# A change to a kernel

A Trainium2 kernel in Tile for eight cores. Each change is traced through the code before it is run; then its result is given, and at the end why.

## The inputs

From the reference program:

~~~python
D_MODEL = 1024
BATCH = 1
SEQ = 256
DEPTH = 2
D_FF = 2816
NSA_HEADS = 8
NSA_GROUPS = 2
NSA_HPG = NSA_HEADS // NSA_GROUPS
NSA_DH = 64
CMP_BLOCK = 32
CMP_STRIDE = 16
CMP_HIDDEN = 256
SEL_BLOCK = 64
SEL_TOPN = 16
WINDOW = 512
Q_BLOCK = 64
GLA_HEADS = 4
GLA_DK = 128
GLA_DV = 256
GLA_RANK = 16
GLA_TAU = 16.0
GLA_CHUNK = 64
REL_BUCKETS = 32
REL_MAX_DIST = 1024
EPS = 1e-6
NEG = -1e30
W_IN_SPLITS = (
    NSA_HEADS * NSA_DH,
    6 * NSA_GROUPS * NSA_DH,
    3 * NSA_HEADS,
    GLA_HEADS * GLA_DK,
    GLA_HEADS * GLA_DK,
    GLA_HEADS * GLA_DV,
    GLA_RANK,
    GLA_HEADS * GLA_DV,
    2 * D_MODEL,
)
D_IN = sum(W_IN_SPLITS)
kernel_name = "hybrid_nsa_gla_macaron_t5bias"
_drawn_inputs = setup_float32
def setup_float32(seed: int = 0) -> dict:
    key = jax.random.key(0)
    ks = jax.random.split(key, 32)
    f32 = jnp.float32
    L, D = DEPTH, D_MODEL
    def w(k, shape, fan_in):
        return jax.random.normal(k, shape, f32) * fan_in ** -0.5
    def gain(k, shape):
        return 1.0 + 0.05 * jax.random.normal(k, shape, f32)
    return {
        "x": jax.random.normal(ks[0], (BATCH, SEQ, D), f32),
        "rel_table": 0.2 * jax.random.normal(ks[1], (REL_BUCKETS, NSA_HEADS), f32),
        "ffn1_norm": gain(ks[2], (L, D)),
        "ffn1_w_gate": w(ks[3], (L, D, D_FF), D),
        "ffn1_w_up": w(ks[4], (L, D, D_FF), D),
        "ffn1_w_down": w(ks[5], (L, D_FF, D), D_FF),
        "mix_norm": gain(ks[6], (L, D)),
        "w_in": w(ks[7], (L, D, D_IN), D),
        "cmp_pos_k": 0.5 * jax.random.normal(ks[8], (L, CMP_BLOCK, NSA_DH), f32),
        "cmp_pos_v": 0.5 * jax.random.normal(ks[9], (L, CMP_BLOCK, NSA_DH), f32),
        "cmp_k_w1": w(ks[10], (L, CMP_BLOCK * NSA_DH, CMP_HIDDEN), CMP_BLOCK * NSA_DH),
        "cmp_k_w2": w(ks[11], (L, CMP_HIDDEN, NSA_DH), CMP_HIDDEN),
        "cmp_v_w1": w(ks[12], (L, CMP_BLOCK * NSA_DH, CMP_HIDDEN), CMP_BLOCK * NSA_DH),
        "cmp_v_w2": w(ks[13], (L, CMP_HIDDEN, NSA_DH), CMP_HIDDEN),
        "gla_a_w2": w(ks[14], (L, GLA_RANK, GLA_HEADS * GLA_DK), GLA_RANK),
        "gla_a_b": 0.1 * jax.random.normal(ks[15], (L, GLA_HEADS * GLA_DK), f32),
        "gla_out_norm": gain(ks[16], (L, GLA_HEADS * GLA_DV)),
        "w_branch_nsa": w(ks[17], (L, NSA_HEADS * NSA_DH, D), NSA_HEADS * NSA_DH),
        "w_branch_gla": w(ks[18], (L, GLA_HEADS * GLA_DV, D), GLA_HEADS * GLA_DV),
        "w_out": w(ks[19], (L, D, D), D),
        "ffn2_norm": gain(ks[20], (L, D)),
        "ffn2_w_gate": w(ks[21], (L, D, D_FF), D),
        "ffn2_w_up": w(ks[22], (L, D, D_FF), D),
        "ffn2_w_down": w(ks[23], (L, D_FF, D), D_FF),
        "final_norm": gain(ks[24], (D,)),
    }
def setup_float32(seed=0):
    import zlib
    import numpy as np
    out = dict(_drawn_inputs(seed))
    spreads = {}
    factors = {'cmp_pos_k': 4.106, 'gla_a_b': 2.979}
    for name, (base, spread) in spreads.items():
        noise = np.random.default_rng([zlib.crc32(name.encode()), seed]).standard_normal(out[name].shape)
        drawn = base * np.exp(spread * noise) if base else spread * noise
        out[name] = __import__('jax').numpy.asarray(drawn.astype(out[name].dtype))
    for name, factor in factors.items():
        out[name] = (out[name] * factor).astype(out[name].dtype)
    return out
def setup_inputs():
    return {k: jnp.asarray(v).astype(jnp.bfloat16) for k, v in setup_float32(0).items()}
~~~

## The kernel

This version passes the check below. Parts that the changes do not touch are left out, as marked.

~~~python
import numpy as np
import ml_dtypes
import concourse.bass as bass
from concourse import mybir
BF = mybir.dt.bfloat16
F32 = mybir.dt.float32
A = mybir.AluOpType
AF = mybir.ActivationFunctionType
AX = mybir.AxisListType.X
NPBF = ml_dtypes.bfloat16
EPS = 1e-6
NEG = -1e30
CLAMP = -40.0
BUCKET_START = [16, 21, 27, 35, 46, 59, 77, 99, 128, 166, 216]
def input_shard_spec():
    a8 = ("core_a", "core_b", "hbm")
    head4 = ("core_a", "core_b")
    quarter = ("core_b", "hbm")
    spec = {
        "x": (None, None, a8),
        "rel_table": (None, a8),
        "ffn1_norm": (None, a8), "mix_norm": (None, a8), "ffn2_norm": (None, a8),
        "final_norm": (a8,), "gla_out_norm": (None, a8),
        "cmp_k_w1": (None, None, quarter), "cmp_v_w1": (None, None, quarter),
        "gla_a_w2": (None, None, head4), "gla_a_b": (None, head4),
        "w_branch_nsa": (None, None, a8), "w_branch_gla": (None, None, a8),
        "w_out": (None, None, a8),
    }
    for f in ("ffn1", "ffn2"):
        spec[f + "_w_gate"] = (None, None, a8)
        spec[f + "_w_up"] = (None, None, a8)
        spec[f + "_w_down"] = (None, a8, None)
    return spec
def _bucket(d):
    if d < 16:
        return d
    return 15 + sum(d >= b for b in BUCKET_START)
def _consts():
    eh = np.zeros((33, 512), np.float32)
    for k in range(512):
        if k < 256:
            eh[_bucket(255 - k), k] = 1.0
        else:
            eh[32, k] = NEG
    sel = np.zeros((8, 64, 8), np.float32)
    for c in range(8):
        sel[c, :, (c // 4) * 4:(c // 4) * 4 + 4] = 1.0
    j = np.arange(128)
    return {
        "eh": eh.astype(NPBF),
        "sel": sel.astype(NPBF),
        "ident": np.eye(128, dtype=np.float32).astype(NPBF),
        "anti": np.eye(128, dtype=np.float32)[::-1].copy().astype(NPBF),
        "tri": (j[:, None] <= j[None, :]).astype(np.float32).astype(NPBF),
        "tval": (np.arange(128)[:, None] >= 31).astype(np.float32).repeat(2, 1).astype(NPBF),
    }
def kernel(tc, ins, outs):
    nc = tc.nc
    V, S, T, P = nc.vector, nc.scalar, nc.tensor, nc.gpsimd
    out = outs[0]
    groups = [list(range(8))]
    S.preload_act_table_set("natural_log_exp_and_others")
    pid = nc.sync.partition_id()
    from contextlib import ExitStack
    with ExitStack() as es:
        cp = es.enter_context(tc.sbuf_pool(name="cp", bufs=1))
        wp2 = es.enter_context(tc.sbuf_pool(name="wp2", bufs=2))
        wp1 = es.enter_context(tc.sbuf_pool(name="wp1", bufs=1))
        wk = es.enter_context(tc.sbuf_pool(name="wk", bufs=2))
        pp = es.enter_context(tc.psum_pool(name="pp", bufs=8))
        dp = es.enter_context(tc.tile_pool(name="dp", bufs=1, space=bass.MemoryType.DRAM))
        cnt = [0]
        def nm(s):
            cnt[0] += 1
            return f"{s}_{cnt[0]}"
        def psum(shape, dt=F32):
            return pp.tile(shape, dt, name=nm("ps"), tag="ps")
        def work(shape, dt, tag):
            return wk.tile(shape, dt, name=nm(tag), tag=tag)
        loads = []
        DEPTH = 3
        def dma(o, i):
            d = nc.sync.dma_start(out=o, in_=i)
            loads.append(d)
            if len(loads) > DEPTH:
                tc.add_manual_dep(d.ins, loads[-1 - DEPTH].ins.name, mybir.DependencyInfo(mybir.DependencyClass.Sync, mybir.DependencyReason.DATA), reason="pace")
            return d
        def dma0(o, i):
            return nc.sync.dma_start(out=o, in_=i)
        xin = cp.tile([128, 2, 128], BF, name="xin")
        dma(xin[:], ins["x"][0].rearrange("(t p) f -> p t f", p=128))
        C = {}
        for k, a in _consts().items():
            if k == "sel":
                tb = nc.inline_tensor(a.reshape(8 * 64, 8), name="c_sel")
                C[k] = cp.tile([64, 8], BF, name="sb_sel")
                dma(C[k][:], tb[bass.ds(pid * 64, 64), :])
            else:
                tb = nc.inline_tensor(a, name="c_" + k)
                C[k] = cp.tile(list(a.shape), BF, name="sb_" + k)
                dma(C[k][:], tb[:, :])
        ident = C["ident"]
        gbf = cp.tile([128, 9], BF, name="gbf")
        for i, k in enumerate(("ffn1_norm", "mix_norm", "ffn2_norm", "gla_out_norm")):
            dma(gbf[:, 2 * i:2 * i + 2], ins[k][:, :].rearrange("l p -> p l"))
        dma(gbf[:, 8:9], ins["final_norm"][:].unsqueeze(1))
        gain = cp.tile([128, 9], F32, name="gain")
        V.tensor_copy(gain[:], gbf[:])
        G_FFN1, G_MIX, G_FFN2, G_GLA, G_FIN = 0, 2, 4, 6, 8
        abbf = cp.tile([128, 2], BF, name="abbf")
        dma(abbf[:], ins["gla_a_b"][:, :].rearrange("l p -> p l"))
        ab = cp.tile([128, 2], F32, name="ab")
        V.tensor_copy(ab[:], abbf[:])
        tval = cp.tile([128, 1], F32, name="tvalf")
        V.tensor_copy(tval[:], C["tval"][:, 0:1])
        ones_bf = cp.tile([128, 128], BF, name="ones_bf")
        V.memset(ones_bf[:], 1.0)
        ones_f = cp.tile([128, 128], F32, name="ones_f")
        V.memset(ones_f[:], 1.0)
        epsc = cp.tile([128, 1], F32, name="epsc")
        V.memset(epsc[:], EPS)
        FW = {}
        def load_ffn(l, f):
            wg = wp2.tile([128, 8, 352], BF, name=nm("wg"), tag="wg")
            wu = wp2.tile([128, 8, 352], BF, name=nm("wu"), tag="wu")
            wd = wp2.tile([128, 3, 1024], BF, name=nm("wd"), tag="wd")
            P.memset(wd[0:32, 2, :], 0.0)
            for t, k in ((wg, "_w_gate"), (wu, "_w_up")):
                src = ins[f + k][l].rearrange("(k p) c -> p k c", p=128)
                for h in range(4):
                    dma(t[:, h * 2:h * 2 + 2, :], src[:, h * 2:h * 2 + 2, :])
            wdr = ins[f + "_w_down"][l]
            for h in range(2):
                dma(wd[:, h, :], wdr[h * 128:h * 128 + 128, :])
            dma(wd[32:128, 2, :], wdr[256:352, :])
            FW[(l, f)] = (wg, wu, wd)
        MW = {}
        def load_mix(l):
            w = {}
            wi = ins["w_in"][l].rearrange("(k p) c -> p k c", p=128)
            def sec(name, width):
                w[name] = wp1.tile([128, 8, width], BF, name=nm(name), tag=name)
                return w[name]
            def col(t, c0, off, n):
                step = 4 if n >= 128 else 8
                for k in range(0, 8, step):
                    dma(t[:, k:k + step, c0:c0 + n], wi[:, k:k + step, off])
            g = pid // 4
            hd = pid // 2
            for name, o in (("wkc", 512), ("wvc", 640)):
                t = sec(name, 128)
                col(t, 0, bass.ds(g * 64 + o, 64), 64)
                P.tensor_copy(t[:, :, 64:128], t[:, :, 0:64])
            t = sec("wlr", 16)
            dma(t[:], wi[:, :, 3352:3368])
            a2 = wp1.tile([16, 128], BF, name=nm("a2"), tag="a2")
            dma(a2[:], ins["gla_a_w2"][l])
            w["a2"] = a2
            pos = wp1.tile([16, 2, 128], BF, name=nm("pos"), tag="pos")
            for i, kv in enumerate(("k", "v")):
                dma(pos[:, i, :], ins[f"cmp_pos_{kv}"][l].rearrange("(m i) d -> m (i d)", i=2))
            w["pos"] = pos
            for kv in ("k", "v"):
                t = wp1.tile([128, 16, 64], BF, name=nm("w1"), tag="w1" + kv)
                src = ins[f"cmp_{kv}_w1"][l].rearrange("(m p) c -> p m c", p=128)
                for h in range(2):
                    dma(t[:, h * 8:h * 8 + 8, :], src[:, h * 8:h * 8 + 8, :])
                w["w1" + kv] = t
            col(sec("wgq", 128), 0, bass.ds(hd * 128 + 1304, 128), 128)
            col(sec("wgk", 128), 0, bass.ds(hd * 128 + 1816, 128), 128)
            t = sec("wq", 128)
            col(t, 0, bass.ds(pid * 64, 64), 64)
            P.tensor_copy(t[:, :, 64:128], t[:, :, 0:64])
            t = sec("wk", 128)
            col(t, 0, bass.ds(g * 64 + 768, 64), 64)
            col(t, 64, bass.ds(g * 64 + 1024, 64), 64)
            t = sec("wn", 387)
            col(t, 128, bass.ds(pid * 128 + 2328, 128), 128)
            col(t, 256, bass.ds(hd * 512 + 2456 - pid * 128, 128), 128)
            col(t, 0, bass.ds(g * 64 + 896, 64), 64)
            col(t, 64, bass.ds(g * 64 + 1152, 64), 64)
            dma(t[:, :, 384:387], wi[:, :, bass.ds(pid * 3 + 1280, 3)])
            for kv in ("k", "v"):
                t = wp1.tile([64, 4, 64], BF, name=nm("w2"), tag="w2" + kv)
                dma(t[:], ins[f"cmp_{kv}_w2"][l].rearrange("(q h) d -> h q d", h=64))
                w["w2" + kv] = t
            t = sec("wrg", 384)
            col(t, 0, bass.ds(pid * 128 + 3368, 128), 128)
            col(t, 128, bass.ds(pid * 128 + 4392, 128), 128)
            col(t, 256, bass.ds(pid * 128 + 5416, 128), 128)
            t = wp1.tile([128, 8, 128], BF, name=nm("wbg"), tag="wbg")
            dma(t[:], ins["w_branch_gla"][l].rearrange("(p k) c -> p k c", k=8))
            w["wbg"] = t
            t = wp1.tile([128, 4, 128], BF, name=nm("wbn"), tag="wbn")
            dma(t[:], ins["w_branch_nsa"][l].rearrange("(p k) c -> p k c", k=4))
            w["wbn"] = t
            t = wp1.tile([128, 8, 128], BF, name=nm("wo"), tag="wo")
            dma(t[:], ins["w_out"][l].rearrange("(p k) c -> p k c", k=8))
            w["wo"] = t
            MW[l] = w
        shared = []
        def rbuf(shape, dt, name):
            t = cp.tile(shape, dt, name=name)
            shared.append(t)
            return t
        NX = 6
        XR = {(i, t): rbuf([128, 8, 128], BF, f"xr{i}_{t}") for i in range(NX + 1) for t in range(2)}
        SR = {(i, t): rbuf([8, 128], F32, f"sr{i}_{t}") for i in range(NX + 1) for t in range(2)}
        DR = {(i, t): rbuf([128, 8, 128], BF, f"dr{i}_{t}") for i in range(4) for t in range(2)}
        HR = {(l, t): rbuf([64, 8, 16], BF, f"hr{l}_{t}") for l in range(2) for t in range(2)}
        OA = {(l, t): rbuf([128, 4, 128], BF, f"oa{l}_{t}") for l in range(2) for t in range(2)}
        OB = {(l, t): rbuf([128, 8, 128], BF, f"ob{l}_{t}") for l in range(2) for t in range(2)}
        YR = {(l, t): rbuf([128, 8, 128], BF, f"yr{l}_{t}") for l in range(2) for t in range(2)}
        nsem = len(shared)
        load_ffn(0, "ffn1")
        xT = [cp.tile([128, 128], F32, name=f"xT{t}") for t in range(2)]
        with tc.collective(replica_groups=groups, shared_outs=[t[:] for t in shared], sems=nsem) as cc:
            semi = [0]
            def bcast(dst, src, pat, rearr=False, **kx):
                sem = cc.sems[semi[0]]
                semi[0] += 1
                kw = {"rearrange": pat} if rearr else {"repeat": pat}
                inc = cc.remote_dma_broadcast_einops(dst, src, remote_sem=sem, **kw, **kx)
                cc.wait_inc(sem, inc, acquire=[dst])
            AG = "R p f -> S p R f"
            A2A = "R p S f -> S p R f"
            def ss_send(i, t):
                sq = work([128, 128], BF, "sq")
                S.activation(sq[:], xT[t][:], AF.Square)
                ps = psum([128, 512])
                T.matmul(ps[0:1, 0:128], ones_bf[:, 0:1], sq[:], start=True, stop=True)
                ssr = work([1, 128], F32, "ssr")
                V.tensor_copy(ssr[:], ps[0:1, 0:128])
                bcast(SR[(i, t)][:], ssr[:], "R p f -> S (R p) f")
            def norm_send(i, t, gcol):
                xg = work([128, 128], BF, "xg")
                V.tensor_scalar(xg[:], xT[t][:], gain[:, gcol:gcol + 1], None, op0=A.mult)
                bcast(XR[(i, t)][:], xg[:], AG)
                ss_send(i, t)
            def rstd_bcast(i, t, col=False):
                ps = psum([128, 512])
                n = 129 if col else 128
                T.matmul(ps[:, 0:128], ones_f[0:8, :], SR[(i, t)][:], start=True, stop=True)
                if col:
                    T.matmul(ps[:, 128:129], SR[(i, t)][:], ones_f[0:8, 0:1], start=True, stop=True)
                ln = work([128, 129], F32, "ln")
                S.activation(ln[:, 0:n], ps[:, 0:n], AF.Ln, bias=epsc[:], scale=1.0 / 1024)
                rb = work([128, 129], F32, "rb")
                S.activation(rb[:, 0:n], ln[:, 0:n], AF.Exp, scale=-0.5)
                return rb
            def bc(ap, n):
                return ap.unsqueeze(1).to_broadcast([ap.shape[0], n, ap.shape[1]])
            def sigm(t_ap, shape, tag):
                e = work(shape, F32, tag + "e")
                cl = work(shape, BF, tag + "c")
                V.tensor_scalar(cl[:], t_ap, CLAMP, None, op0=A.max)
                S.activation(e[:], cl[:], AF.Exp, scale=-1.0)
                S.activation(e[:], e[:], AF.Ln, bias=1.0)
                s = work(shape, BF, tag + "s")
                S.activation(s[:], e[:], AF.Exp, scale=-1.0)
                return s
            FF = {}
            def proj3(dst, w, X):
                for m, c0 in enumerate((0, 128, 224)):
                    for k in range(8):
                        T.matmul(dst[:, m * 128:m * 128 + 128], w[:, k, c0:c0 + 128], X[:, k, :], start=k == 0, stop=k == 7)
            def ffn_gate(l, f, xi, t):
                rb = rstd_bcast(xi, t)
                gp = psum([128, 512])
                proj3(gp, FW[(l, f)][0], XR[(xi, t)])
                tt = work([128, 384], BF, "ft")
                V.tensor_tensor(tt[:].rearrange("p (m f) -> p m f", m=3), gp[:, 0:384].rearrange("p (m f) -> p m f", m=3), bc(rb[:, 0:128], 3), op=A.mult)
                s = sigm(tt[:], [128, 384], "f")
                m_ = work([128, 384], BF, "fm")
                V.tensor_tensor(m_[:], tt[:], s[:], op=A.mult)
                FF[t] = {"rb": rb, "m": m_}
            def ffn_up(l, f, xi, t):
                up = psum([128, 512])
                proj3(up, FW[(l, f)][1], XR[(xi, t)])
                act = work([128, 384], BF, "fa")
                V.tensor_tensor(act[:], up[:, 0:384], FF[t]["m"][:], op=A.mult)
                FF[t]["act"] = act
            def ffn_down(l, f, t, di):
                wd = FW[(l, f)][2]
                act = FF[t]["act"]
                ds = work([128, 8, 128], BF, "fds")
                for h in range(2):
                    dps = psum([128, 512])
                    for f4 in range(4):
                        for kt in range(3):
                            c = (h * 4 + f4) * 128
                            T.matmul(dps[:, f4 * 128:f4 * 128 + 128], wd[:, kt, c:c + 128], act[:, kt * 128:kt * 128 + 128], start=kt == 0, stop=kt == 2)
                    o = ds[:, h * 4:h * 4 + 4, :].rearrange("p a b -> p (a b)")
                    if h == 0:
                        V.tensor_copy(o, dps[:])
                    else:
                        S.activation(o, dps[:], AF.Copy)
                bcast(DR[(di, t)][:], ds[:], A2A, rearr=True)
            def ffn_sum(t, di):
                ps = psum([128, 512])
                for r in range(8):
                    T.matmul(ps[:, 0:128], ident[:], DR[(di, t)][:, r, :], start=r == 0, stop=r == 7)
                tmp = work([128, 128], F32, "fx")
                V.scalar_tensor_tensor(tmp[:], ps[:, 0:128], 0.5, FF[t]["rb"][:, 0:128], op0=A.mult, op1=A.mult)
                V.tensor_tensor(xT[t][:], xT[t][:], tmp[:], op=A.add)
            def ffn(l, f, xi, di):
                ffn_gate(l, f, xi, 0)
                ffn_up(l, f, xi, 0)
                ffn_gate(l, f, xi, 1)
                ffn_down(l, f, 0, di)
                ffn_up(l, f, xi, 1)
                ffn_down(l, f, 1, di)
            relx = cp.tile([33, 1], BF, name="relx")
            V.memset(relx[32:33, :], 1.0)
            dma(relx[0:32, :], ins["rel_table"][:, :])
            ps = psum([128, 512])
            T.matmul(ps[0:1, :], relx[:], C["eh"][:], start=True, stop=True)
            frow = cp.tile([1, 512], BF, name="frow")
            V.tensor_copy(frow[:], ps[0:1, :])
            fd = dp.tile([1, 512], BF, name="fd")
            dma(fd[:], frow[:])
            HB, HC = [], []
            for t in range(2):
                ns = 128 * (t + 1)
                nb = (7, 15)[t]
                hb = cp.tile([128, ns], BF, name=f"hb{t}")
                hc = cp.tile([128, nb], BF, name=f"hc{t}")
                fa = fd[:]
                off = 255 - 128 * t - 127
                dma(hb[:], bass.AP(fa.tensor, fa.offset + off, [[1, 128], [1, ns]]))
                dma(hc[:], bass.AP(fa.tensor, fa.offset + off + 31, [[1, 128], [16, nb]]))
                HB.append(hb)
                HC.append(hc)
            LS = {}
            def layer_state(l):
                st = {
                    "kT": cp.tile([128, 256], BF, name=f"kT{l}"),
                    "kc2": cp.tile([128, 2, 258], BF, name=f"kc2{l}"),
                    "kcT": cp.tile([64, 16], BF, name=f"kcT{l}"),
                    "hv": cp.tile([64, 8, 16], BF, name=f"hv{l}"),
                    "v": [cp.tile([128, 384], BF, name=f"v{l}_{t}") for t in range(2)],
                    "kA": cp.tile([128, 128], BF, name=f"kA{l}"),
                    "hb": cp.tile([64, 2], F32, name=f"hbias{l}"),
                }
                LS[l] = st
                w = MW[l]
                for i, kv in enumerate(("k", "v")):
                    pt = psum([128, 1024], BF)
                    T.transpose(pt[:, 0:16], w["pos"][:, i, :], ident[0:16, 0:16])
                    p2 = work([128, 16], BF, "pos2")
                    V.tensor_copy(p2[:], pt[:, 0:16])
                    ps = psum([128, 512])
                    for m in range(16):
                        T.matmul(ps[0:64, 0:1], w["w1" + kv][:, m, :], p2[:, m:m + 1], start=m == 0, stop=m == 15)
                    V.tensor_copy(st["hb"][:, i:i + 1], ps[0:64, 0:1])
                return st
            def transposed(X, w, dst, c0, wd=128):
                for k in range(8):
                    T.matmul(dst[0:wd, c0:c0 + 128], w[:, k, :], X[:, k, :], start=k == 0, stop=k == 7)
            MS = {}
            NB = ((7, 0), (8, 7))
            def m_cmp_in(l, xi, t):
# ... lines 363 to 365 left out
                X = XR[(xi, t)]
                rb = rstd_bcast(xi, t, col=True)
                r128 = rb[:, 0:128]
                t0 = t * 128
                ms = MS[(l, t)] = {"r": r128, "rcol": rb[:, 128:129], "X": X, "w": w, "st": st}
                p1 = psum([128, 512])
                transposed(X, w["wkc"], p1, 0)
                transposed(X, w["wvc"], p1, 128)
                c3 = p1[:, 0:256].rearrange("p (a f) -> p a f", a=2)
                V.tensor_tensor(st["kc2"][0:64, :, 1 + t0:129 + t0], c3[0:64], bc(r128[0:64], 2), op=A.mult)
                V.tensor_tensor(st["kc2"][64:128, :, t0:128 + t0], c3[64:128], bc(r128[64:128], 2), op=A.mult)
            def m_cmp_hid(l, t):
                ms = MS[(l, t)]
                st, w = ms["st"], ms["w"]
                nb, c0 = NB[t]
                hp = psum([128, 512])
                for i, kv in enumerate(("k", "v")):
                    for m in range(16):
                        s0 = 1 + 2 * m + 16 * c0
                        T.matmul(hp[0:64, i * 8:i * 8 + nb], w["w1" + kv][:, m, :], st["kc2"][:, i, s0:s0 + 16 * (nb - 1) + 1:16], start=m == 0, stop=m == 15)
                z = work([64, 2, 8], F32, "cz")
                if nb < 8:
                    V.memset(z[:, :, nb:8], 0.0)
                V.tensor_tensor(z[:, :, 0:nb], hp[0:64, 0:16].rearrange("p (a f) -> p a f", a=2)[:, :, 0:nb], st["hb"][:].unsqueeze(2).to_broadcast([64, 2, nb]), op=A.add)
                z2 = z[:].rearrange("p a b -> p (a b)")
                s = sigm(z2, [64, 16], "c")
                hh = work([64, 16], BF, "ch")
                V.tensor_tensor(hh[:], z2, s[:], op=A.mult)
                hs = work([64, 8, 16], BF, "chs")
                V.tensor_tensor(hs[:], bc(hh[:], 8), C["sel"][:].unsqueeze(2).to_broadcast([64, 8, 16]), op=A.mult)
                bcast(HR[(l, t)][:], hs[:], A2A, rearr=True)
            def m_gla_in(l, t):
                ms = MS[(l, t)]
                st, w, X, r128 = ms["st"], ms["w"], ms["X"], ms["r"]
                p3 = psum([128, 512])
                transposed(X, w["wlr"], p3, 256, 16)
                lr = work([16, 128], BF, "lr")
                V.tensor_tensor(lr[:], p3[0:16, 256:384], r128[0:16], op=A.mult)
                transposed(X, w["wgq"], p3, 0)
                transposed(X, w["wgk"], p3, 128)
                gq = work([128, 2, 128], BF, "gq")
                V.tensor_tensor(gq[:], p3[:, 0:256].rearrange("p (a f) -> p a f", a=2), bc(r128, 2), op=A.mult)
                ms.update(lr=lr, gq=gq)
            def m_gla_decay(l, t):
                ms = MS[(l, t)]
                st, w, gq = ms["st"], ms["w"], ms["gq"]
                ap_ = psum([128, 512])
                T.matmul(ap_[:, 0:128], w["a2"][:], ms["lr"][:], start=True, stop=True)
                ax = work([128, 128], F32, "ax")
                S.activation(ax[:], ap_[:, 0:128], AF.Abs, bias=ab[:, l:l + 1])
                mn = work([128, 128], F32, "mn")
                V.tensor_scalar(mn[:], ap_[:, 0:128], ab[:, l:l + 1], 0.0, op0=A.add, op1=A.min)
                S.activation(ax[:], ax[:], AF.Exp, scale=-1.0)
                S.activation(ax[:], ax[:], AF.Ln, bias=1.0)
# ... lines 420 to 439 left out
            def m_gla_core(l, t):
                ms = MS[(l, t)]
                st, eb, qd, ki, km = ms["st"], ms["eb"], ms["qd"], ms["ki"], ms["km"]
                at = psum([128, 512])
                T.matmul(at[:, 0:64], ki[:], qd[:, 0:64], start=True, stop=True)
                T.matmul(at[:, 64:128], ki[:], qd[:, 64:128], start=True, stop=True)
                T.matmul(at[0:64, 256:320], km[:], qd[:, 64:128], start=True, stop=True)
                if t == 1:
                    T.matmul(at[:, 128:192], st["kA"][:], qd[:, 0:64], start=True, stop=True)
                    T.matmul(at[:, 192:256], st["kA"][:], ms["qx"][:], start=True, stop=True)
                ats = work([128, 256], BF, "ats")
                V.tensor_tensor(ats[:, 0:64], at[:, 0:64], C["tri"][:, 0:64], op=A.mult)
                V.tensor_tensor(ats[64:128, 64:128], at[64:128, 64:128], C["tri"][64:128, 64:128], op=A.mult)
                S.activation(ats[0:64, 64:128], at[0:64, 256:320], AF.Copy)
                if t == 1:
                    S.activation(ats[:, 128:256], at[:, 128:256], AF.Copy)
                op = psum([128, 512])
                for half in range(2):
                    vc = slice(128 + half * 128, 256 + half * 128)
                    oc = slice(half * 128, half * 128 + 128)
                    T.matmul(op[:, oc], st["v"][t][:, vc], ats[:, 0:128], start=True, stop=t == 0)
                    if t == 1:
                        T.matmul(op[:, oc], st["v"][0][:, vc], ats[:, 128:256], start=False, stop=True)
                sq = work([128, 256], BF, "gsq")
                S.activation(sq[:], op[:, 0:256], AF.Square)
# ... lines 465 to 481 left out
            def m_qk(l, t):
                ms = MS[(l, t)]
                st, w, X, r128 = ms["st"], ms["w"], ms["X"], ms["r"]
                t0 = t * 128
                p2 = psum([128, 512])
                transposed(X, w["wq"], p2, 0)
                transposed(X, w["wk"], p2, 128)
                qT = work([128, 128], BF, "qT")
                V.scalar_tensor_tensor(qT[:], p2[:, 0:128], 0.125, r128, op0=A.mult, op1=A.mult)
                V.tensor_tensor(st["kT"][:, t0:t0 + 128], p2[:, 128:256], r128, op=A.mult)
                ms["qT"] = qT
            def m_nat(l, t):
                ms = MS[(l, t)]
                st, w, X, rcol = ms["st"], ms["w"], ms["X"], ms["rcol"]
                p4 = psum([128, 512])
                for k in range(8):
                    T.matmul(p4[:, 0:387], X[:, k, :], w["wn"][:, k, :], start=k == 0, stop=k == 7)
                S.activation(st["v"][t][:], p4[:, 0:384], AF.Copy, scale=rcol)
                gt = work([128, 4], F32, "gt")
                V.tensor_scalar(gt[:, 0:3], p4[:, 384:387], rcol, CLAMP, op0=A.mult, op1=A.max)
                S.activation(gt[:, 0:3], gt[:, 0:3], AF.Exp, scale=-1.0)
                V.tensor_scalar(gt[:, 0:3], gt[:, 0:3], 1.0, None, op0=A.add)
                ms["gt"] = gt
# ... lines 505 to 532 left out
            def m_cmp_score(l, t):
                ms = MS[(l, t)]
                st, w = ms["st"], ms["w"]
                nb, c0 = NB[t]
                nbt = c0 + nb
                hr = HR[(l, t)]
                V.tensor_copy(st["hv"][:, :, c0:c0 + nb], hr[:, :, 8:8 + nb])
                kp = psum([128, 512])
                for r in range(8):
                    T.matmul(kp[0:64, 0:nb], w["w2k"][:, r % 4, :], hr[:, r, 0:nb], start=r == 0, stop=r == 7)
                V.tensor_copy(st["kcT"][:, c0:c0 + nb], kp[0:64, 0:nb])
                for r in range(8):
                    T.matmul(kp[0:nbt, 64:128], st["hv"][:, r, 0:nbt], w["w2v"][:, r % 4, :], start=r == 0, stop=r == 7)
# ... lines 546 to 548 left out
            def m_cmp_soft(l, t):
                ms = MS[(l, t)]
                st = ms["st"]
                nb, c0 = NB[t]
                nbt = c0 + nb
                cps = psum([128, 512])
                T.matmul(cps[:, 0:nbt], ms["qT"][0:64, :], st["kcT"][:, 0:nbt], start=True, stop=False)
                T.matmul(cps[:, 0:nbt], C["anti"][:], HC[t][:], start=False, stop=True)
                mx, sm, pr, gt = ms["mx"], ms["sm"], ms["pr"], ms["gt"]
                V.reduce_max(mx[:, 2:3], cps[:, 0:nbt], axis=AX, negate=True)
                pc = work([128, 16], BF, "pc")
                S.activation(pc[:, 0:nbt], cps[:, 0:nbt], AF.Exp, bias=mx[:, 2:3], accum_out=sm[:, 2:3])
# ... lines 561 to 563 left out
                if t == 0:
                    V.tensor_tensor(sc[:, 0:1], sc[:, 0:1], tval[:], op=A.mult)
                V.tensor_scalar(pc[:, 0:nbt], pc[:, 0:nbt], sc[:, 0:1], None, op0=A.mult)
                ms["pc"] = pc
            def m_tok_T(l, t):
                ms = MS[(l, t)]
                ns, nt = 128 * (t + 1), t + 1
                sm, pr, gt = ms["sm"], ms["pr"], ms["gt"]
                sc = work([128, 4], F32, "sc2")
# ... lines 573 to 575 left out
                for i in range(2):
                    V.tensor_scalar(pr[:, i, 0:ns], pr[:, i, 0:ns], sc[:, i:i + 1], None, op0=A.mult)
                    for kt in range(nt):
                        j = i * nt + kt
                        T.transpose(tp[:, j * 128:j * 128 + 128], pr[:, i, kt * 128:kt * 128 + 128], ident[:])
                pT = work([128, 512], BF, "pT")
                V.tensor_copy(pT[:, 0:2 * nt * 128], tp[:, 0:2 * nt * 128])
                ms["pT"] = pT
            def m_cmp_T(l, t):
                ms = MS[(l, t)]
                nbt = sum(NB[t])
                tp = psum([128, 1024], BF)
                T.transpose(tp[0:nbt, 0:128], ms["pc"][:, 0:nbt], ident[:])
                pcT = work([16, 128], BF, "pcT")
                V.tensor_copy(pcT[0:nbt, :], tp[0:nbt, 0:128])
                ms["pcT"] = pcT
            def m_pv(l, t):
# ... lines 593 to 597 left out
                for i in range(2):
                    for kt in range(nt):
                        j = i * nt + kt
                        T.matmul(op[0:64, 0:128], st["v"][kt][:, i * 64:i * 64 + 64], pT[:, j * 128:j * 128 + 128], start=j == 0, stop=False)
                T.matmul(op[0:64, 0:128], ms["vc"][0:nbt, :], ms["pcT"][0:nbt, :], start=False, stop=True)
                oa = work([64, 128], BF, "oa")
                V.tensor_copy(oa[:], op[0:64, 0:128])
                bcast(OA[(l, t)][:], oa[:], "R (a k) f -> S (R a) k f", sizes={"k": 4})
            def m_br_gla(l, t):
                ms = MS[(l, t)]
                ps = psum([128, 512])
                for r in range(8):
                    T.matmul(ps[:, 128:256], ms["w"]["wbg"][:, r, :], OB[(l, t)][:, r, :], start=r == 0, stop=r == 7)
                ms["br"] = ps
            def m_br_nsa(l, t):
                ms = MS[(l, t)]
                ps = ms["br"]
                for r in range(4):
                    T.matmul(ps[:, 0:128], ms["w"]["wbn"][:, r, :], OA[(l, t)][:, r, :], start=r == 0, stop=r == 3)
                yt = work([128, 256], F32, "yt")
                V.tensor_tensor(yt[:], ps[:, 0:256], ms["sg"][:, 128:384], op=A.mult)
                y = work([128, 128], BF, "y")
                V.tensor_tensor(y[:], yt[:, 0:128], yt[:, 128:256], op=A.add)
                bcast(YR[(l, t)][:], y[:], "R (a k) f -> S (R a) k f", sizes={"k": 8})
            def m_out(l, t):
                ps = psum([128, 512])
                for r in range(8):
                    T.matmul(ps[:, 0:128], MW[l]["wo"][:, r, :], YR[(l, t)][:, r, :], start=r == 0, stop=r == 7)
                V.tensor_tensor(xT[t][:], xT[t][:], ps[:, 0:128], op=A.add)
            def mix(l, xi):
                m_cmp_in(l, xi, 0)
                m_gla_in(l, 0)
                m_cmp_hid(l, 0)
                m_gla_decay(l, 0)
                m_qk(l, 0)
                m_nat(l, 0)
                m_scores(l, 0)
                m_cmp_in(l, xi, 1)
                m_gla_core(l, 0)
                m_gla_in(l, 1)
                m_gates(l, 0)
                m_cmp_score(l, 0)
                m_cmp_hid(l, 1)
                m_gla_decay(l, 1)
                m_cmp_soft(l, 0)
                m_gla_out(l, 0)
                m_tok_T(l, 0)
                m_qk(l, 1)
                m_cmp_T(l, 0)
                m_pv(l, 0)
                m_nat(l, 1)
                m_scores(l, 1)
                m_gla_core(l, 1)
                m_br_gla(l, 0)
                m_gates(l, 1)
                m_cmp_score(l, 1)
                m_br_nsa(l, 0)
                m_gla_out(l, 1)
                m_cmp_soft(l, 1)
                m_tok_T(l, 1)
                m_cmp_T(l, 1)
                m_pv(l, 1)
                m_out(l, 0)
                norm_send(3 * l + 2, 0, G_FFN2 + l)
                m_br_gla(l, 1)
                m_br_nsa(l, 1)
                m_out(l, 1)
                norm_send(3 * l + 2, 1, G_FFN2 + l)
            es.enter_context(tc.manual_schedule(engines={mybir.EngineType.PE, mybir.EngineType.SP}))
            for t in range(2):
                pt = psum([128, 1024], BF)
                T.transpose(pt[:, 0:128], xin[:, t, :], ident[:])
                V.tensor_copy(xT[t][:], pt[:, 0:128])
                norm_send(0, t, G_FFN1)
            load_mix(0)
            load_ffn(0, "ffn2")
            load_ffn(1, "ffn1")
            for l in range(2):
                ffn(l, "ffn1", 3 * l, 2 * l)
                for t in range(2):
                    ffn_sum(t, 2 * l)
                    norm_send(3 * l + 1, t, G_MIX + l)
                mix(l, 3 * l + 1)
                if l == 0:
                    load_mix(1)
                    load_ffn(1, "ffn2")
                ffn(l, "ffn2", 3 * l + 2, 2 * l + 1)
                for t in range(2):
                    ffn_sum(t, 2 * l + 1)
                    if l == 0:
                        norm_send(3, t, G_FFN1 + 1)
            for t in range(2):
                x = xT[t]
                xg = work([128, 128], BF, "xg")
                V.tensor_scalar(xg[:], x[:], gain[:, G_FIN:G_FIN + 1], None, op0=A.mult)
                pt = psum([128, 1024], BF)
                T.transpose(pt[:, 0:128], xg[:], ident[:])
                xn = work([128, 128], BF, "xn")
                V.tensor_copy(xn[:], pt[:, 0:128])
                bcast(XR[(6, t)][:], xn[:], AG)
                sq = work([128, 128], BF, "sq")
                S.activation(sq[:], x[:], AF.Square)
                ps = psum([128, 512])
                T.matmul(ps[0:1, 0:128], ones_bf[:, 0:1], sq[:], start=True, stop=True)
                ssr = work([1, 128], F32, "ssr")
                V.tensor_copy(ssr[:], ps[0:1, 0:128])
                bcast(SR[(6, t)][:], ssr[:], "R p f -> S (R p) f")
            for t in range(2):
                ps = psum([128, 512])
                T.matmul(ps[:, 0:1], SR[(6, t)][:], ones_f[0:8, 0:1], start=True, stop=True)
                rc = work([128, 1], F32, "rc")
                S.activation(rc[:], ps[:, 0:1], AF.Ln, bias=epsc[:], scale=1.0 / 1024)
                S.activation(rc[:], rc[:], AF.Exp, scale=-0.5)
                fo = work([128, 1024], BF, "fo")
                V.tensor_scalar(fo[:], XR[(6, t)][:].rearrange("p r f -> p (r f)"), rc[:], None, op0=A.mult)
                dma0(out[0, t * 128:t * 128 + 128, :], fo[:])
~~~

## The check

Each version is built for the chip and then run in the instruction-level simulator with its race detector on. The run must end, and the outputs must be finite and agree with the reference within bounds. A version can fail by a data race, a semaphore race, a deadlock, NaN or inf, wrong values, a read of memory that it has not written, or a refusal by the build. The simulator fills memory that was never written with NaN and refuses most reads of bytes that still belong to an earlier tile. Tile gives a tile its slot at its first write; tiles of one tag take their slots in the order in which the code first writes them, while other ready work may be reordered; a deadlock over slots is found when the kernel is built.

## Change 1, to the kernel above

~~~diff
--- before.py
+++ after.py
@@ -78,41 +78,48 @@
         def work(shape, dt, tag):
             return wk.tile(shape, dt, name=nm(tag), tag=tag)
         loads = []
-        DEPTH = 3
-        def dma(o, i):
+        LIMIT = 2.7
+        def dma(o, i, cost=0.73):
             d = nc.sync.dma_start(out=o, in_=i)
-            loads.append(d)
-            if len(loads) > DEPTH:
-                tc.add_manual_dep(d.ins, loads[-1 - DEPTH].ins.name, mybir.DependencyInfo(mybir.DependencyClass.Sync, mybir.DependencyReason.DATA), reason="pace")
+            tot, j = cost, len(loads) - 1
+            while j >= 0 and tot + loads[j][1] <= LIMIT:
+                tot += loads[j][1]
+                j -= 1
+            if j >= 0:
+                tc.add_manual_dep(d.ins, loads[j][0].ins.name, mybir.DependencyInfo(mybir.DependencyClass.Sync, mybir.DependencyReason.DATA), reason="pace")
+            loads.append((d, cost))
             return d
         def dma0(o, i):
             return nc.sync.dma_start(out=o, in_=i)
         xin = cp.tile([128, 2, 128], BF, name="xin")
-        dma(xin[:], ins["x"][0].rearrange("(t p) f -> p t f", p=128))
+        dma(xin[:], ins["x"][0].rearrange("(t p) f -> p t f", p=128), 0.36)
         C = {}
-        for k, a in _consts().items():
+        cin = _consts()
+        def const(k):
+            a = cin[k]
             if k == "sel":
                 tb = nc.inline_tensor(a.reshape(8 * 64, 8), name="c_sel")
                 C[k] = cp.tile([64, 8], BF, name="sb_sel")
-                dma(C[k][:], tb[bass.ds(pid * 64, 64), :])
+                dma(C[k][:], tb[bass.ds(pid * 64, 64), :], 0.05)
             else:
                 tb = nc.inline_tensor(a, name="c_" + k)
                 C[k] = cp.tile(list(a.shape), BF, name="sb_" + k)
-                dma(C[k][:], tb[:, :])
+                dma(C[k][:], tb[:, :], 0.18)
+        const("ident")
         ident = C["ident"]
         gbf = cp.tile([128, 9], BF, name="gbf")
-        for i, k in enumerate(("ffn1_norm", "mix_norm", "ffn2_norm", "gla_out_norm")):
-            dma(gbf[:, 2 * i:2 * i + 2], ins[k][:, :].rearrange("l p -> p l"))
-        dma(gbf[:, 8:9], ins["final_norm"][:].unsqueeze(1))
         gain = cp.tile([128, 9], F32, name="gain")
-        V.tensor_copy(gain[:], gbf[:])
+        ghalf = cp.tile([128, 9], F32, name="ghalf")
         G_FFN1, G_MIX, G_FFN2, G_GLA, G_FIN = 0, 2, 4, 6, 8
         abbf = cp.tile([128, 2], BF, name="abbf")
-        dma(abbf[:], ins["gla_a_b"][:, :].rearrange("l p -> p l"))
         ab = cp.tile([128, 2], F32, name="ab")
-        V.tensor_copy(ab[:], abbf[:])
         tval = cp.tile([128, 1], F32, name="tvalf")
-        V.tensor_copy(tval[:], C["tval"][:, 0:1])
+        for i, k in enumerate(("ffn1_norm", "mix_norm", "ffn2_norm", "gla_out_norm")):
+            dma(gbf[:, 2 * i:2 * i + 2], ins[k][:, :].rearrange("l p -> p l"), 0.11)
+            if i == 0:
+                V.tensor_copy(gain[:, 0:2], gbf[:, 0:2])
+        dma(gbf[:, 8:9], ins["final_norm"][:].unsqueeze(1), 0.06)
+        V.tensor_copy(gain[:, 2:9], gbf[:, 2:9])
         ones_bf = cp.tile([128, 128], BF, name="ones_bf")
         V.memset(ones_bf[:], 1.0)
         ones_f = cp.tile([128, 128], F32, name="ones_f")
@@ -120,19 +127,21 @@
         epsc = cp.tile([128, 1], F32, name="epsc")
         V.memset(epsc[:], EPS)
         FW = {}
+        wdbuf = [cp.tile([128, 3, 1024], BF, name=f"wdb{i}") for i in range(2)]
+        for i in range(2):
+            V.memset(wdbuf[i][0:32, 2, :], 0.0)
         def load_ffn(l, f):
             wg = wp2.tile([128, 8, 352], BF, name=nm("wg"), tag="wg")
             wu = wp2.tile([128, 8, 352], BF, name=nm("wu"), tag="wu")
-            wd = wp2.tile([128, 3, 1024], BF, name=nm("wd"), tag="wd")
-            P.memset(wd[0:32, 2, :], 0.0)
+            wd = wdbuf[len(FW) % 2]
             for t, k in ((wg, "_w_gate"), (wu, "_w_up")):
                 src = ins[f + k][l].rearrange("(k p) c -> p k c", p=128)
                 for h in range(4):
-                    dma(t[:, h * 2:h * 2 + 2, :], src[:, h * 2:h * 2 + 2, :])
+                    dma(t[:, h * 2:h * 2 + 2, :], src[:, h * 2:h * 2 + 2, :], 0.54)
             wdr = ins[f + "_w_down"][l]
             for h in range(2):
-                dma(wd[:, h, :], wdr[h * 128:h * 128 + 128, :])
-            dma(wd[32:128, 2, :], wdr[256:352, :])
+                dma(wd[:, h, :], wdr[h * 128:h * 128 + 128, :], 0.77)
+            dma(wd[32:128, 2, :], wdr[256:352, :], 0.58)
             FW[(l, f)] = (wg, wu, wd)
         MW = {}
         def load_mix(l):
@@ -148,17 +157,15 @@
             g = pid // 4
             hd = pid // 2
             for name, o in (("wkc", 512), ("wvc", 640)):
-                t = sec(name, 128)
-                col(t, 0, bass.ds(g * 64 + o, 64), 64)
-                P.tensor_copy(t[:, :, 64:128], t[:, :, 0:64])
+                col(sec(name, 128), 0, bass.ds(g * 64 + o, 64), 64)
             t = sec("wlr", 16)
-            dma(t[:], wi[:, :, 3352:3368])
+            dma(t[:], wi[:, :, 3352:3368], 0.45)
             a2 = wp1.tile([16, 128], BF, name=nm("a2"), tag="a2")
-            dma(a2[:], ins["gla_a_w2"][l])
+            dma(a2[:], ins["gla_a_w2"][l], 0.03)
             w["a2"] = a2
             pos = wp1.tile([16, 2, 128], BF, name=nm("pos"), tag="pos")
             for i, kv in enumerate(("k", "v")):
-                dma(pos[:, i, :], ins[f"cmp_pos_{kv}"][l].rearrange("(m i) d -> m (i d)", i=2))
+                dma(pos[:, i, :], ins[f"cmp_pos_{kv}"][l].rearrange("(m i) d -> m (i d)", i=2), 0.03)
             w["pos"] = pos
             for kv in ("k", "v"):
                 t = wp1.tile([128, 16, 64], BF, name=nm("w1"), tag="w1" + kv)
@@ -168,9 +175,7 @@
                 w["w1" + kv] = t
             col(sec("wgq", 128), 0, bass.ds(hd * 128 + 1304, 128), 128)
             col(sec("wgk", 128), 0, bass.ds(hd * 128 + 1816, 128), 128)
-            t = sec("wq", 128)
-            col(t, 0, bass.ds(pid * 64, 64), 64)
-            P.tensor_copy(t[:, :, 64:128], t[:, :, 0:64])
+            col(sec("wq", 128), 0, bass.ds(pid * 64, 64), 64)
             t = sec("wk", 128)
             col(t, 0, bass.ds(g * 64 + 768, 64), 64)
             col(t, 64, bass.ds(g * 64 + 1024, 64), 64)
@@ -179,10 +184,10 @@
             col(t, 256, bass.ds(hd * 512 + 2456 - pid * 128, 128), 128)
             col(t, 0, bass.ds(g * 64 + 896, 64), 64)
             col(t, 64, bass.ds(g * 64 + 1152, 64), 64)
-            dma(t[:, :, 384:387], wi[:, :, bass.ds(pid * 3 + 1280, 3)])
+            dma(t[:, :, 384:387], wi[:, :, bass.ds(pid * 3 + 1280, 3)], 0.45)
             for kv in ("k", "v"):
                 t = wp1.tile([64, 4, 64], BF, name=nm("w2"), tag="w2" + kv)
-                dma(t[:], ins[f"cmp_{kv}_w2"][l].rearrange("(q h) d -> h q d", h=64))
+                dma(t[:], ins[f"cmp_{kv}_w2"][l].rearrange("(q h) d -> h q d", h=64), 0.18)
                 w["w2" + kv] = t
             t = sec("wrg", 384)
             col(t, 0, bass.ds(pid * 128 + 3368, 128), 128)
@@ -192,12 +197,40 @@
             dma(t[:], ins["w_branch_gla"][l].rearrange("(p k) c -> p k c", k=8))
             w["wbg"] = t
             t = wp1.tile([128, 4, 128], BF, name=nm("wbn"), tag="wbn")
-            dma(t[:], ins["w_branch_nsa"][l].rearrange("(p k) c -> p k c", k=4))
+            dma(t[:], ins["w_branch_nsa"][l].rearrange("(p k) c -> p k c", k=4), 0.4)
             w["wbn"] = t
             t = wp1.tile([128, 8, 128], BF, name=nm("wo"), tag="wo")
             dma(t[:], ins["w_out"][l].rearrange("(p k) c -> p k c", k=8))
             w["wo"] = t
             MW[l] = w
+        relx = cp.tile([33, 1], BF, name="relx")
+        HB, HC = [], []
+        def bias_load():
+            for k in ("eh", "anti", "tri", "tval", "sel"):
+                const(k)
+            V.memset(relx[32:33, :], 1.0)
+            dma(relx[0:32, :], ins["rel_table"][:, :], 0.02)
+            dma(abbf[:], ins["gla_a_b"][:, :].rearrange("l p -> p l"), 0.11)
+            V.tensor_copy(ab[:], abbf[:])
+            V.tensor_copy(tval[:], C["tval"][:, 0:1])
+        def bias_build():
+            ps = psum([128, 512])
+            T.matmul(ps[0:1, :], relx[:], C["eh"][:], start=True, stop=True)
+            frow = cp.tile([1, 512], BF, name="frow")
+            V.tensor_copy(frow[:], ps[0:1, :])
+            fd = dp.tile([1, 512], BF, name="fd")
+            dma0(fd[:], frow[:])
+            for t in range(2):
+                ns = 128 * (t + 1)
+                nb = (7, 15)[t]
+                hb = cp.tile([128, ns], BF, name=f"hb{t}")
+                hc = cp.tile([128, nb], BF, name=f"hc{t}")
+                fa = fd[:]
+                off = 255 - 128 * t - 127
+                dma0(hb[:], bass.AP(fa.tensor, fa.offset + off, [[1, 128], [1, ns]]))
+                dma0(hc[:], bass.AP(fa.tensor, fa.offset + off + 31, [[1, 128], [16, nb]]))
+                HB.append(hb)
+                HC.append(hc)
         shared = []
         def rbuf(shape, dt, name):
             t = cp.tile(shape, dt, name=name)
@@ -212,7 +245,9 @@
         OB = {(l, t): rbuf([128, 8, 128], BF, f"ob{l}_{t}") for l in range(2) for t in range(2)}
         YR = {(l, t): rbuf([128, 8, 128], BF, f"yr{l}_{t}") for l in range(2) for t in range(2)}
         nsem = len(shared)
+        es.enter_context(tc.manual_schedule(engines={mybir.EngineType.PE, mybir.EngineType.SP}))
         load_ffn(0, "ffn1")
+        bias_load()
         xT = [cp.tile([128, 128], F32, name=f"xT{t}") for t in range(2)]
         with tc.collective(replica_groups=groups, shared_outs=[t[:] for t in shared], sems=nsem) as cc:
             semi = [0]
@@ -310,27 +345,6 @@
                 ffn_down(l, f, 0, di)
                 ffn_up(l, f, xi, 1)
                 ffn_down(l, f, 1, di)
-            relx = cp.tile([33, 1], BF, name="relx")
-            V.memset(relx[32:33, :], 1.0)
-            dma(relx[0:32, :], ins["rel_table"][:, :])
-            ps = psum([128, 512])
-            T.matmul(ps[0:1, :], relx[:], C["eh"][:], start=True, stop=True)
-            frow = cp.tile([1, 512], BF, name="frow")
-            V.tensor_copy(frow[:], ps[0:1, :])
-            fd = dp.tile([1, 512], BF, name="fd")
-            dma(fd[:], frow[:])
-            HB, HC = [], []
-            for t in range(2):
-                ns = 128 * (t + 1)
-                nb = (7, 15)[t]
-                hb = cp.tile([128, ns], BF, name=f"hb{t}")
-                hc = cp.tile([128, nb], BF, name=f"hc{t}")
-                fa = fd[:]
-                off = 255 - 128 * t - 127
-                dma(hb[:], bass.AP(fa.tensor, fa.offset + off, [[1, 128], [1, ns]]))
-                dma(hc[:], bass.AP(fa.tensor, fa.offset + off + 31, [[1, 128], [16, nb]]))
-                HB.append(hb)
-                HC.append(hc)
             LS = {}
             def layer_state(l):
                 st = {
@@ -344,6 +358,8 @@
                 }
                 LS[l] = st
                 w = MW[l]
+                for n in ("wkc", "wvc", "wq"):
+                    V.tensor_copy(w[n][:, :, 64:128], w[n][:, :, 0:64])
                 for i, kv in enumerate(("k", "v")):
                     pt = psum([128, 1024], BF)
                     T.transpose(pt[:, 0:16], w["pos"][:, i, :], ident[0:16, 0:16])
@@ -663,25 +679,27 @@
                 m_br_nsa(l, 1)
                 m_out(l, 1)
                 norm_send(3 * l + 2, 1, G_FFN2 + l)
-            es.enter_context(tc.manual_schedule(engines={mybir.EngineType.PE, mybir.EngineType.SP}))
             for t in range(2):
                 pt = psum([128, 1024], BF)
                 T.transpose(pt[:, 0:128], xin[:, t, :], ident[:])
                 V.tensor_copy(xT[t][:], pt[:, 0:128])
                 norm_send(0, t, G_FFN1)
+            bias_build()
             load_mix(0)
             load_ffn(0, "ffn2")
-            load_ffn(1, "ffn1")
             for l in range(2):
                 ffn(l, "ffn1", 3 * l, 2 * l)
+                if l == 0:
+                    load_ffn(1, "ffn1")
                 for t in range(2):
                     ffn_sum(t, 2 * l)
                     norm_send(3 * l + 1, t, G_MIX + l)
                 mix(l, 3 * l + 1)
                 if l == 0:
                     load_mix(1)
+                ffn(l, "ffn2", 3 * l + 2, 2 * l + 1)
+                if l == 0:
                     load_ffn(1, "ffn2")
-                ffn(l, "ffn2", 3 * l + 2, 2 * l + 1)
                 for t in range(2):
                     ffn_sum(t, 2 * l + 1)
                     if l == 0:
~~~

### Trace

**1. Hunks in order.**
- `dma`: pacing changes from three-back to a cost window (`LIMIT` 2.7); `loads` now holds pairs.
- Constants: `const(k)` on demand; only `ident` is loaded at the top.
- Gains: `gain` is filled by two copies; tile `ghalf` is added; the `ab`/`tval` copies move.
- `wd`: leaves rotating pool `wp2` for two fixed `cp` tiles `wdbuf`, zeroed once by V; `P.memset` goes.
- `load_mix`: three `P.tensor_copy` duplications (wkc, wvc, wq) leave; V copies appear in `layer_state`.
- `bias_load`/`bias_build`: the relx, eh, frow, fd, HB, HC work is split and moved; its last DMAs use `dma0`.
- `manual_schedule` (PE, SP) is entered before `load_ffn(0, "ffn1")`.
- `load_ffn(1, "ffn1")` and `load_ffn(1, "ffn2")` move after the ffn calls that precede them.

**2. Pacing.** Can the loop index badly or make a cycle? For the first call `loads` is empty, j = -1, no dep, then the pair (xin, 0.36) is appended. `ident`: tot 0.18, j = 0, 0.54 ≤ 2.7, j = -1, no dep. A middle trip with all costs 0.73: tot 0.73, 1.46, 2.19, next 2.92 > 2.7, so two older loads fit and the third older becomes the producer, exactly `loads[-3]` as before. A run of 0.54 costs: five fit (2.70, subject to float rounding), so the dep lands four or five back. The producer is always at an index below the new entry, and `d` is appended only afterwards, so every edge points backwards in trace order. `loads[j][0].ins.name` matches the pair form. These edges carry no data dependence of their own, so a looser one removes only pacing. One thing to test: whether any data relied on pacing. The `fd` write followed by `hb0` had a gap of one in the old list, inside the three-back window, so the old pacing did not order it either; the dependency tracking on the DRAM tile did.

**3. Constants.** Keys of `_consts()`: eh, sel, ident, anti, tri, tval. `const("ident")` plus the five in `bias_load` gives all six. Readers: `C["tval"]` is read at the end of `bias_load`, after its DMA; `C["eh"]` in `bias_build`, called later; `sel`, `tri`, `anti` only in mix functions. `ident` is bound after its `const`. No KeyError and no unwritten read.

**4. Gains.** `gbf` 0:2 is written at i = 0, then copied to `gain[:, 0:2]`. The remaining DMAs write 2:4, 4:6, 6:8 and 8:9, then `V.tensor_copy(gain[:, 2:9], gbf[:, 2:9])`. All nine columns are covered once. The first use `G_FFN1` = 0 and later `G_FFN1 + 1` = 1 lie in the first copy; 2..8 in the second. `ghalf` has no printed reader or writer; with no first write it holds no slot. `ab` is written in `bias_load` before `m_gla_decay` reads it.

**5. `wdbuf`.** Which buffer does each load take? `len(FW)` is read before the assignment: (0,ffn1) → 0, (0,ffn2) → 1, (1,ffn1) → 2 % 2 = 0, (1,ffn2) → 3 % 2 = 1. A fixed tile has no rotation, so a load traced before the old readers would make those readers take the new weights. Load 3 is now traced after `ffn(0, "ffn1")`, whose `ffn_down` for t = 0 and 1 has read buffer 0; load 4 after `ffn(0, "ffn2")`, the reader of buffer 1. Both are write-after-read pairs in trace order, which Tile orders by semaphores. Load 2 goes into the untouched buffer 1. The moved call lines close the question.
The zero rows: the memset writes `[0:32, 2, :]`; DMAs write `[:, 0]`, `[:, 1]` and `[32:128, 2]`. No load overwrites rows 0:32 of block 2, so zeros survive for the second use. That block multiplies act rows from columns 224:352, whose first 32 repeat 224:256, so zeros are needed and present. Space: 2 × 6144 bytes leave `wp2` and enter `cp`; no growth.

**6. Rotating `wg`/`wu`.** Two slots; load 3 needs slot 0, released by the gate and up matmuls of (0,ffn1), traced earlier. SP holds at that DMA while PE finishes; PE needs weights whose DMAs precede it on SP. Could PE need a DMA behind it? `load_mix(0)` and `load_ffn(0,"ffn2")` were already queued earlier, so mix(0) and the next ffn are fed. Load 4 waits for (0,ffn2) readers, whose own weights were load 2. `load_mix(1)` sits after mix(0) as before. No backward edge appears.

**7. Duplicated columns.** `m_cmp_hid` relies on the second half of `kc2` (partitions 64:128) from duplicated weight columns. Who writes 64:128 now? `layer_state`: `V.tensor_copy(w[n][:, :, 64:128], w[n][:, :, 0:64])` for wkc, wvc, wq. `w = MW[l]` stands one line above. The call of `layer_state` is in left-out lines of `m_cmp_in`, before the printed body uses `st` and before `transposed(X, w["wkc"], p1, 0)`; in trace order the copies precede those reads, and `m_qk` comes later. Source and destination columns are disjoint, SBUF to SBUF, bf16, start partition 0: legal for V. For l = 1 `MW[1]` names new tiles, filled by `load_mix(1)`, and the copies run again. Their DMAs write 0:64 first, so the copies read written bytes.

**8. Bias table.** `relx` row 32 is set by memset (start partition 32), rows 0:32 by DMA, then the matmul with K = 33. `psum` and `dp` are defined earlier. `HB`/`HC` are lists created outside; `bias_build()` is called before the loop and so before m_scores. Address check: t = 0, off = 128, last index 128 + 127 + 127 = 382; hc 128 + 31 + 127 + 96 = 382; t = 1, off = 0, hb last 127 + 255 = 382, hc 31 + 127 + 224 = 382, all below 512. The Trainium skill's DMA page says two DMAs on one queue are not ordered without waiting for the first's semaphore; Tile tracks `fd` through the same tensor, so the wait is its own.
Does SP in order lock here? `dma0(fd)` waits for V, which waits for the PE matmul, which stands behind the xin transposes and sum matmuls. Those need xin, `ident` and V/S work, while relx and eh were issued before on SP. `load_mix(0)` behind it feeds nothing needed earlier. No cycle.

**9. Schedule context.** Under `manual_schedule` the initial PE and SP work keeps code order: `load_ffn`, `bias_load`, then the collective. All their waits point backwards. The context is now outside the collective and still closes with `es`, after it, as before. What the builder does differently with that nesting is not printed; nothing printed shows a conflict. Psum tiles stay in PE order, eight slots, each with its evacuation traced beside it; moving the bias tile behind four others needs no extra bank.

**10. Removed waits.** The Pool copies and memsets took no hand-written semaphore; `bcast` and the semaphore count `nsem` are untouched, since `shared` is the same list and every `bcast` call remains.

**11. Weighing.** No fault was followed to a failure. The riskiest new access is the third load's DMA into `wdbuf[0]`; it is closed by `load_ffn(1, "ffn1")` standing after `ffn(l, "ffn1", ...)`. Remaining doubt lies in the earlier entry of the manual schedule and the left-out call of `layer_state`. The forecast is that the version passes.

Verdict before the run: it passes the check (chance of passing: 87 in 100).

### Result

The version passed the check.

## Why change 1 passed

A near version deadlocked:

~~~text
concourse.bass_interp.DeadlockException: Deadlock detected!
Tile wu_35_340 (needed by I-345, InstDMACopy from kernel.py::83) is waiting for a slot of tag 'wu' of pool 'wp2' (bufs=2); all of that tag's slots are held by wu_2_197, wu_33_327.
If the tiles on a line above must be live at the same time, raise bufs= for their tag or give some of them another tag.
Core 0, ins I-346, InstDMACopy from kernel.py::83 deadlocked waiting for instruction I-345, InstDMACopy from kernel.py::83 to start in instruction I-346
Core 0, ins I-347, InstDMACopy from kernel.py::83 deadlocked waiting for instruction I-346, InstDMACopy from kernel.py::83 to start in instruction I-347
[cut]
~~~

From that version to this one:

~~~diff
--- before.py
+++ after.py
@@ -688,7 +688,8 @@
             load_mix(0)
             load_ffn(0, "ffn2")
-            load_ffn(1, "ffn1")
             for l in range(2):
                 ffn(l, "ffn1", 3 * l, 2 * l)
+                if l == 0:
+                    load_ffn(1, "ffn1")
                 for t in range(2):
                     ffn_sum(t, 2 * l)
@@ -697,6 +698,7 @@
                 if l == 0:
                     load_mix(1)
+                ffn(l, "ffn2", 3 * l + 2, 2 * l + 1)
+                if l == 0:
                     load_ffn(1, "ffn2")
-                ffn(l, "ffn2", 3 * l + 2, 2 * l + 1)
                 for t in range(2):
                     ffn_sum(t, 2 * l + 1)
~~~

The fragile place is the fixed buffer `wd = wdbuf[len(FW) % 2]`. The loads take buffers 0, 1, 0, 1, so `load_ffn(1, "ffn1")` rewrites the buffer that `ffn(0, "ffn1")` reads. A fixed tile has no rotation, so the order in the code decides which write a read depends on. Here that call stands after `ffn(l, "ffn1", 3 * l, 2 * l)`, and `load_ffn(1, "ffn2")` stands after the ffn that reads buffer 1.

The near version traced the third load first. `ffn_down` for t = 0 then depended on the new `wd` DMAs. Those follow the `wu` DMAs on SP, which `manual_schedule` keeps in code order. The third `wu`, `wu_35_340`, needs the slot of `wu_2_197`, whose last reader is `ffn_up` for t = 1. That stands on PE behind the first `ffn_down`, so the circle closes. The message names the `wu` wait and the DMAs from `nc.sync.dma_start` held in turn behind it; the PE half is likely, read from the code. `wg` is not named: both `ffn_gate` calls precede that `ffn_down`.

The second move prevents the same circle on buffer 1; that move alone was not run. The kernel before the change also had the third load ahead of the loop. There `wd` came from `wp2` as a new tile, so the old readers kept the old tile.

The rule comes from the code and the message.

On a chip. No chip run of this version is shown, and a pass in the simulator leaves that open.

The trace in hindsight. The forecast was right. Step 5 decided it: the third load into buffer 0 is safe because the call stands after its readers. Step 6 treated the `wg`/`wu` slots apart from `wd`; the near run's circle needs both together. Step 9 is false in "each with its evacuation traced beside it": the tile of `m_br_gla(l, 0)` is read out only in `m_br_nsa(l, 0)`, after `m_gates(l, 1)` and `m_cmp_score(l, 1)`. The recounted numbers hold: 6144 bytes, index 382, four psum tiles ahead of the bias tile. Step 7 rested on the left-out call of `layer_state`, and step 9 guessed at the nesting of the schedule context; the pass settles both for the simulator.

To carry over. When a rotating tile becomes a fixed buffer reused by index, check that each refill stands in the code after the last reader of the old contents. On queues kept in code order, follow the refill together with the slot waits of the loads queued ahead of it.
